# A change to a kernel

A Trainium2 kernel in raw Bass. Each change is traced through the code before it is run; then its result is given, and at the end why.

## The inputs

From the reference program:

~~~python
D_MODEL = 2048
BATCH = 1
SEQ = 256
DEPTH = 1
HEAD_DIM = 128
N_HEADS = 4
BRANCH_WIDTH = N_HEADS * HEAD_DIM
N_BRANCHES = 4
DIFF_DIM = HEAD_DIM // 2
IDX_HEADS = 16
IDX_DIM = 64
TOPK_MAX = 256
DILATED_CONFIGS = ((128, 1), (512, 4), (2048, 16))
N_BUCKETS = 32
MAX_DISTANCE = 2048
BLOCK_Q = 128
RMS_EPS = 1e-6
N_BIAS_HEADS = 3 * N_HEADS
QKV_COLS = 3 * BRANCH_WIDTH
IN_SIZES = (N_BRANCHES * BRANCH_WIDTH, N_BRANCHES * D_MODEL, QKV_COLS, IDX_HEADS * IDX_DIM,
            IDX_DIM, IDX_HEADS, QKV_COLS, N_HEADS, QKV_COLS, QKV_COLS)
IN_OFFSETS = tuple(int(o) for o in np.cumsum(IN_SIZES)[:-1])
N_IN = int(sum(IN_SIZES))
MIX_WIDTH = D_MODEL
GROUP_WIDTH = MIX_WIDTH // 4
N_HEADS_PER_MIXER = GROUP_WIDTH // HEAD_DIM
CHUNK = 128
SHORT_CONV = 3
CONFORMER_CONV = 31
POOL_WINDOWS = (2, 4, 8, 16)
POOL_GROUP = GROUP_WIDTH // len(POOL_WINDOWS)
D_FF = ((8 * D_MODEL // 3 + 255) // 256) * 256
PLE_DIM = 256
EPS = 1e-6
A_COLS = 2 * GROUP_WIDTH
def setup_inputs(seed=0):
    out = dict(first_inputs(seed))
    for name, value in second_inputs(seed + 1).items():
        if name != "x":
            out[name + "_2"] = value
    return out
def setup_inputs(seed=0):
    import zlib
    import numpy as np
    out = dict(_drawn_inputs(seed))
    spreads = {}
    factors = {'diff_lk1': 5.892,
     'diff_lq2': 6.225,
     'diff_subln_w': 3.534,
     'sgu_ln_g_2': 6.134,
     'sgu_ln_b_2': 33.152,
     'sgu_b_2': 4.474,
     'cf_conv_b_2': 5.005,
     'cf_ln_g_2': 3.726,
     'cf_ln_b_2': 8.0,
     'norm_ple_g_2': 34.9,
     'pool_scale_2': 3.158,
     'norm_ffn_g_2': 3.449}
    for name, (base, spread) in spreads.items():
        noise = np.random.default_rng([zlib.crc32(name.encode()), seed]).standard_normal(out[name].shape)
        drawn = base * np.exp(spread * noise) if base else spread * noise
        out[name] = jnp.asarray(drawn.astype(out[name].dtype))
    for name, factor in factors.items():
        out[name] = (out[name] * factor).astype(out[name].dtype)
    return out
~~~

## The kernel

This version passes the check below. Parts that the changes do not touch are left out, as marked.

~~~python
from contextlib import ExitStack
import numpy as np
import concourse.bass as bass
from concourse import mybir
F32 = mybir.dt.float32
F32R = mybir.dt.float32r
I32 = mybir.dt.int32
ACT = mybir.ActivationFunctionType
ALU = mybir.AluOpType
AX = mybir.AxisListType
NEG = -1.0e30
TAKEN = -3.0e38
EPS = 1e-6
R = 5
H = 4
# ... lines 16 to 18 left out
UNIT = 2048
# ... lines 20 to 24 left out
def rows(t, n):
    return bass.AP(t.tensor, t.offset, [[0, 128], [1, n]])
# ... lines 27 to 30 left out
def c4(ap):
    return ap.rearrange("p (c t) -> p c t", c=4)
class Group:
    def __init__(self, number, name, kind, W, cols, parts, first):
        self.number, self.name, self.kind, self.W, self.cols, self.parts = number, name, kind, W, cols, parts
        self.first, self.last = first, first + len(parts) - 1
        self.by_act = name[0] in ("narrow", "qi", "v", "q", "gate", "v2", "scc", "proj", "ple")
        self.freed = 0
K16 = [[(4 * q + k, 4 * q + k) for k in range(4)] for q in range(4)]
MIX_ORDER = (0, 3, 2, 1)
def plan(A):
    groups, units = [], []
# ... lines 43 to 83 left out
    freed = {True: 0, False: 0}
    for g in groups:
        freed[g.by_act] += 1
        g.freed = freed[g.by_act]
    return groups, units
def build_hybrid(nc, A, C, out, scratch):
    with ExitStack() as ctx:
        def sem(name):
            return ctx.enter_context(nc.semaphore(name))
        def sb(name, shape, dt=F32, where=None):
            return (where or ctx).enter_context(nc.sbuf_tensor(name, shape, dt))
        hi = [sb(f"hi{i}", [128, UNIT], F32R) for i in range(H)]
        raw, lo = [], []
# ... lines 97 to 100 left out
        XH = sb("XH", [128, 16, 256], F32R)
        XL = sb("XL", [128, 16, 256], F32R)
# ... lines 103 to 105 left out
        TR = sb("TR", [128, 256])
# ... lines 107 to 111 left out
        def small(n):
            nsm[0] += n
            assert nsm[0] <= 440
            return SM[:, nsm[0] - n:nsm[0]]
        ONE = TR[:, 128:256]
# ... lines 117 to 121 left out
        with ExitStack() as p1:
# ... lines 123 to 129 left out
            QI = sb("QI", [128, 8, 256], F32, p1)
# ... lines 131 to 147 left out
        with ExitStack() as p2:
            MH = sb("MH", [128, 16, 256], F32R, p2)
            ML = sb("ML", [128, 16, 256], F32R, p2)
            X = sb("X", [128, 2, 2048], F32, p2)
            FW = sb("FW", [128, 2048], F32, p2)
        with ExitStack() as p3:
            HP = sb("HP", [128, 4, 288], F32, p3)
            CA = sb("CA", [128, 4, 256], F32, p3)
            CB = sb("CB", [128, 4, 256], F32, p3)
            ST = sb("ST", [128, 3, 256], F32, p3)
            B = sb("B", [128, 4, 1024], F32, p3)
            sb("pad", [128, 1024 * 8 - 1152 - 2048 - 768 - 4096], F32, p3)
            sb("Xagain", [128, 2, 2048], F32, p3)
            B4 = sb("B4", [128, 1088], F32, p3)
            B5 = sb("B5", [128, 1088], F32, p3)
            SW = sb("SW", [128, 4, 128], F32, p3)
# ... lines 164 to 170 stand in the diff
            THF = sb("THF", [128, 1024], F32, p4)
            PP = sb("PP", [128, 2, 256], F32, p4)
            PH = sb("PH", [128, 2, 256], F32R, p4)
            PL = sb("PL", [128, 2, 256], F32R, p4)
            sb("pad4", [128, 8192 - 3072 - 1536], F32, p4)
            sb("Xlast", [128, 2, 2048], F32, p4)
            PJ = sb("PJ", [128, 2, 2048], F32, p4)
        with ExitStack() as p5:
            FG = sb("FG", [128, 2048], F32, p5)
# ... lines 180 to 185 left out
        psA = ctx.enter_context(nc.psum_tensor("psA", [128, 2, 1024], F32))
        psB = ctx.enter_context(nc.psum_tensor("psB", [128, 2, 1024], F32))
        L = [psB[:, 0, 0:384], psB[:, 0, 512:896]]
        PT = psB[:, 1, 0:384]
        OB = psB[:, 1, 512:768]
        JK = psB[:, 0, 0:512]
        quads = [c4(x) for x in (psA[:, 0, :], psA[:, 1, :], psB[:, 0, :], psB[:, 1, :])]
        SPREAD = psB[:, 1, 0:64].rearrange("p (t c) -> p t c", t=2)
        FB, ssp, NW, rx, w0 = small(4), small(4), small(16), small(2), small(2)
        rh, rw, rq, rd, rback = small(2), small(2), small(2), small(2), small(2)
        SUB, lam, pr, s2 = small(1), small(1), small(2), small(2)
        WI, FF, m8 = small(32), small(8), small(16)
# ... lines 198 to 204 stand in the diff
        WI2 = WI.rearrange("p (t c) -> p t c", t=2)
        ls2 = ls.rearrange("p (t c) -> p t c", t=2)
        raw_landed = [sem(f"raw_landed{i}") for i in range(R)]
        hi_made, lo_made, unit_done = sem("hi_made"), sem("lo_made"), sem("unit_done")
        first_landed = [sem(f"first_landed{i}") for i in range(4)]
        first_high, first_low = sem("first_high"), sem("first_low")
        bank_act, bank_dve = sem("bank_act"), sem("bank_dve")
        act_step, dve_step = sem("act_step"), sem("dve_step")
        x_landed = [sem(f"x_landed{i}") for i in range(4)]
        id_landed, vr_landed, rb_landed, oh_landed, fc_landed = [sem(n + "_landed") for n in ("id", "vr", "rb", "oh", "fc")]
        rb_filled, zeros_made, squares_made, rx_made = sem("rb_filled"), sem("zeros_made"), sem("squares_made"), sem("rx_made")
        rd_made, rx_spread, rx_copied, ki_made = sem("rd_made"), sem("rx_spread"), sem("rx_copied"), sem("ki_made")
        nw_turned, nw_made, x_turned, xh_made, xl_made = [sem(n) for n in ("nw_turned", "nw_made", "x_turned", "xh_made", "xl_made")]
        vec_turned, vec_made, sub_made = sem("vec_turned"), sem("vec_made"), sem("sub_made")
        bias_dotted, bias_made, bias_out, bt_landed = [sem(n) for n in ("bias_dotted", "bias_made", "bias_out", "bt_landed")]
        z_tanh = sem("z_tanh")
        spread_done, wi_made, ff_made = sem("spread_done"), sem("wi_made"), sem("ff_made")
        lam_dot, lam_exp = sem("lam_dot"), sem("lam_exp")
        index_dotted, relu_made, index_added = sem("index_dotted"), sem("relu_made"), sem("index_added")
        softlog_made, ls_made, cum_dotted, cq_made = [sem(n) for n in ("softlog_made", "ls_made", "cum_dotted", "cq_made")]
        lsb_made, cum2_dotted, nm_made = sem("lsb_made"), sem("cum2_dotted"), sem("nm_made")
        logits_dotted, logits_read, max_made, exp_made = [sem(n) for n in ("logits_dotted", "logits_read", "max_made", "exp_made")]
        probs_turned, probs_copied, comb_made = sem("probs_turned"), sem("probs_copied"), sem("comb_made")
        values_dotted, heads_read, subsq_made, diff_scaled = [sem(n) for n in ("values_dotted", "heads_read", "subsq_made", "diff_scaled")]
        flip_turned, flip_high, flip_low = sem("flip_turned"), sem("flip_high"), sem("flip_low")
        merged_made, fw_landed = sem("merged_made"), sem("fw_landed")
        xr_landed = [sem(f"xr_landed{i}") for i in range(4)]
        ss1_made, h_made, ss2_made, ss3_made, ss4_made, ss5_made = [sem(n) for n in (
            "ss1_made", "h_made", "ss2_made", "ss3_made", "ss4_made", "ss5_made")]
        srd_made, sb_dotted, sb_made = sem("srd_made"), sem("sb_dotted"), sem("sb_made")
        ln_landed, bs_landed, pw_landed, sw_landed = [sem(n + "_landed") for n in ("ln", "bs", "pw", "sw")]
        sw_turned, sw_made = sem("sw_turned"), sem("sw_made")
        cf_tanh, conv_taps, cm_dotted, cm_made, ca_centered, cv_squared = [sem(n) for n in (
            "cf_tanh", "conv_taps", "cm_dotted", "cm_made", "ca_centered", "cv_squared")]
        var_dotted, ca_normed, cn_tanh, cn_made = [sem(n) for n in ("var_dotted", "ca_normed", "cn_tanh", "cn_made")]
        gelu_sq, gelu_in, gelu_th = sem("gelu_sq"), sem("gelu_in"), sem("gelu_th")
        sgu_mean, sgu_sq, sgu_scale, sgu_norm, sgu_v_made = [sem(n) for n in (
            "sgu_mean", "sgu_sq", "sgu_scale", "sgu_norm", "sgu_v_made")]
        spatial_dotted, sgu_made, pool_ready, pool_dotted = [sem(n) for n in (
            "spatial_dotted", "sgu_made", "pool_ready", "pool_dotted")]
        mix_high, mix_low, short_taps = sem("mix_high"), sem("mix_low"), sem("short_taps")
        ffn_scales, p_landed, p_turned, ph_made, pt_made = [sem(n) for n in (
# ... lines 247 to 253 stand in the diff
        landed, total_landed = [], [0] * R
        for u, (g, _) in enumerate(units):
            total_landed[u % R] += 0 if u == 0 else 32 if g.kind == "narrow" or not isinstance(g.cols, (int, type(None))) else 16
            landed.append(total_landed[u % R])
        def freed(name):
            return named[name].freed
        def done(name):
            return named[name].last + 1
        def bank(g):
            return psA[:, g.number % 2, :]
        MERGED, FIRST, SECOND, HIDDEN, THIRD = 4, 8, 12, 16, 27
# ... lines 265 to 269 left out
        MERGE = {95 + 20 * f: f for f in range(4)}
        TURN1 = {160 + 4 * f: f for f in range(4)}
        TURN2 = {208 + 4 * f: f for f in range(4)}
        TURN3 = {347 + 3 * f: f for f in range(4)}
# ... lines 274 to 279 stand in the diff
            return [(h, c) for h in range(4) for c in range(2)] if b == 2 else [(h, 0) for h in range(4)]
        def turn_of(b, i):
            if b == 2:
                return ((i - 3) // 2, 2) if i in (3, 5, 7, 9) else None
# ... lines 284 to 296 left out
        outv = out[0].rearrange("(t p) n -> p t n", p=128)
        xv = A["x"][0].rearrange("(t p) n -> p t n", p=128)
        def sync_program(e):
            def input_half(c):
                for t in range(2):
                    s = slice(1024 * c, 1024 * c + 1024)
                    e.dma_start(X0[:, t, s], A["x"][0, 128 * t:128 * t + 128, s]).then_inc(x_landed[2 * t + c], 16)
            input_half(0)
# ... lines 305 to 315 stand in the diff
                places = [(g.cols, 512)] if isinstance(g.cols, int) else [(c, 256) for c in g.cols or ()]
                if g.kind == "narrow":
                    places = [(12800, 80), (14416, 4)]
                width = sum(n for _, n in places)
                dst = raw[slot][:, 0:nk * width].rearrange("p (k n) -> p k n", k=nk)
                if u >= R:
                    e.wait_ge(unit_done, u - R + 1)
                at = 0
# ... lines 324 to 334 stand in the diff
                             (VR[72:76, :], vec("cf_ln_b_2")), (VR[76:80, :], vec("pool_scale_2")),
                             (VR[80:81, :], A["diff_subln_w"]),
                             (VR[81:93, :], A["sc_conv_w_2"].rearrange("a j (r c) -> (a j r) c", c=128)),
                             (CR[:, :], A["cf_conv_w_2"].rearrange("a j (r c) -> (a j r) c", c=128)),
# ... lines 339 to 341 left out
            e.dma_start(RB[0:32, :], A["rel_bias"]).then_inc(rb_landed, 16)
            for dst, src in ((OH[0:33, :, :], C["c_oh"]), (CM[:, :], C["c_cm"]), (FB, rows(A["fox_b_f"], 4)),
                             (LQ[:, 0:64], rows(A["diff_lq1"], 64)), (LQ[:, 64:128], rows(A["diff_lk1"], 64)),
# ... lines 345 to 353 left out
            for f in range(4):
                e.dma_start(cols(f), xv[:, :, 512 * f:512 * f + 512]).then_inc(xr_landed[f], 16)
                if f == 0:
                    e.dma_start(FW[:, :], rows(A["final_norm_w"], 2048)).then_inc(fw_landed, 16)
            e.wait_ge(unit_done, done(("out", 3)))
# ... lines 359 to 365 stand in the diff
            e.wait_ge(unit_done, done(("out2", 3)))
            e.dma_start(PP[:, :, :], A["p_2"][0, 0].rearrange("(t p) c -> p t c", p=128)).then_inc(p_landed, 16)
            e.wait_ge(unit_done, done(("down", 11)))
            e.dma_start(FG[:, :], rows(A["final_norm_g_2"], 2048)).then_inc(fg_landed, 16)
        def tensor_program(e):
            def three(dst, A2, B2, first, last):
                e.matmul(dst, A2[0], B2[0], start=first, stop=False, skip_group_check=True)
                e.matmul(dst, A2[0], B2[1], start=False, stop=False, skip_group_check=True)
                return e.matmul(dst, A2[1], B2[0], start=False, stop=last, skip_group_check=True)
# ... lines 375 to 382 left out
            def await_operand(g, i):
# ... lines 384 to 388 left out
                elif name == "branch":
                    e.wait_ge(flip_low, n % 4 + 1)
                elif name == "out":
                    e.wait_ge(flip_low, MERGED + i + 1)
                elif name in ("cf", "v2", "u2", "zd", "scc", "sch", "bg"):
                    e.wait_ge(flip_low, FIRST + i + 1)
                elif name == "out2":
                    e.wait_ge(mix_low, i + 1)
                elif name in ("fg", "fu"):
                    e.wait_ge(flip_low, SECOND + i + 1)
                elif name == "down":
                    e.wait_ge(flip_low, HIDDEN + 4 * (n // 4) + i + 1)
                elif name == "proj":
                    e.wait_ge(pt_made, 1)
                else:
                    e.wait_ge(flip_low, THIRD + i + 1)
            def unit(u):
                g, i = units[u]
                hh, ll, ps = hi[u % H], lo[u % R], bank(g)
                AH, AL = operand(g.name[0])
                part = g.parts[i]
                if u:
                    e.wait_ge(lo_made, u + 1)
                await_operand(g, i)
                if i == 0 and g.number >= 2:
                    before = groups[g.number - 2]
                    e.wait_ge(bank_act if before.by_act else bank_dve, before.freed)
                for j, (_, kb) in enumerate(part):
                    first = i == 0 and j == 0
# ... lines 418 to 420 left out
                    elif u == 0:
                        e.wait_ge(lo_made, 1)
                    if g.kind == "narrow":
                        c = slice(84 * j, 84 * j + 84)
                        x = three(ps[0:84, 0:256], (hh[:, c], ll[:, c]), (AH[:, kb, :], AL[:, kb, :]), first, last)
                    elif g.kind == "N":
                        c = slice(512 * j, 512 * j + 512)
                        for t in range(2):
                            s = slice(128 * t, 128 * t + 128)
                            x = three(ps[:, 512 * t:512 * t + 512], (AH[:, kb, s], AL[:, kb, s]), (hh[:, c], ll[:, c]), first, last)
                    else:
                        for c in range(4):
                            s = slice(512 * j + 128 * c, 512 * j + 128 * c + 128)
# ... lines 434 to 439 stand in the diff
                    for t in range(2):
                        x = e.transpose(ps[:, k, 128 * t:128 * t + 128], src(t, k), ID[:, :])
                x.then_inc(flip_turned, 1)
            def turn_x(half):
# ... lines 444 to 453 left out
            def vectors():
# ... lines 455 to 457 left out
                e.transpose(psB[:, 1, 512:636], CR[:, :], ID[0:124, 0:124]).then_inc(vec_turned, 1)
            def biases():
# ... lines 460 to 463 left out
                e.matmul(psB[0:4, 0, 512:896], RB[:, 8:12], OH[0:33, 1, :], start=True, stop=True).then_inc(bias_dotted, 1)
            def spread():
                e.wait_ge(bank_act, freed(("narrow", 0)))
# ... lines 467 to 470 left out
                e.matmul(psB[64:128, 0, 0:256], ID[0:64, 0:64], KI[0:64, :], start=True, stop=True).then_inc(spread_done, 1)
            def index_head(h):
                o, b, i = 64 * (h % 2), h // 2, h % 2
                if h == 0:
                    e.wait_ge(bank_act, freed(("qi", 1)))
# ... lines 476 to 479 left out
                e.matmul(L[i][:, 256:384], QI[o:o + 64, b, 0:128], KI[o:o + 64, 0:128], start=True, stop=True).then_inc(index_dotted, 1)
# ... lines 481 to 496 left out
            def attend(b, i):
# ... lines 498 to 526 left out
                if i < len(jobs(b)):
# ... lines 528 to 530 left out
                    if i == 0:
                        e.wait_ge(bank_act, freed(("q", b)))
                        e.wait_ge(bank_dve, freed(("k", b)))
                    if i < 2 and b == 0:
                        e.wait_ge(nm_made, 4)
                    elif i < 2:
                        e.wait_ge(flip_low, b)
# ... lines 538 to 548 left out
            def merge(f):
                src = MG[f % 2].rearrange("p (t n) -> p t n", t=2)
                e.wait_ge(merged_made, f + 1)
                e.wait_ge(flip_low, MERGED + f)
                flip(lambda t, k: src[:, t, 128 * k:128 * k + 128], 1)
            def turn_h(n, f):
                e.wait_ge(flip_low, n)
                flip(lambda t, k: X[:, t, 512 * f + 128 * k:512 * f + 128 * k + 128], 1)
            def spatial():
# ... lines 558 to 570 stand in the diff
                    x = e.matmul(dst, ONE, src[:, c, :], start=c == 0, stop=c == 3)
                x.then_inc(counted, 1)
            def side(u):
                if u == 1:
                    turn_x(1)
                if u == 6:
# ... lines 577 to 579 left out
                    e.matmul(psB[:, 0, 0:256], ONE, RD[:, :], start=True, stop=True).then_inc(rx_spread, 1)
# ... lines 581 to 596 left out
                if u == 172:
                    e.wait_ge(srd_made, 1)
                    e.wait_ge(ss2_made, 4)
                    e.matmul(psB[:, 0, 0:256], ONE, ST[:, 0, :], start=True, stop=True).then_inc(sb_dotted, 1)
# ... lines 601 to 613 left out
                if u == 197:
# ... lines 615 to 617 left out
                    e.wait_ge(sgu_made, 1)
# ... lines 619 to 624 left out
                if u in TURN2:
                    e.wait_ge(bank_dve, freed(("out2", TURN2[u])))
# ... lines 627 to 635 left out
                if u in TURNH:
                    j = TURNH[u]
                    e.wait_ge(bank_dve, freed(("fu", j)))
                    e.wait_ge(flip_low, HIDDEN + j)
                    flip(lambda t, k: HB[:, t, 128 * k:128 * k + 128], 1)
                if u in TURN3:
                    e.wait_ge(bank_dve, freed(("down", 8 + TURN3[u])))
                    turn_h(THIRD + TURN3[u], TURN3[u])
            e.wait_ge(zeros_made, 1)
            for _ in range(WARM):
                e.matmul(psA[:, 0, 0:256], QI[:, 0, 0:128], QI[:, 0, :], start=True, stop=True)
# ... lines 647 to 657 stand in the diff
                steps[0] += 1
                x.then_inc(act_step, 1)
                e.wait_ge(act_step, steps[0])
            def split(u):
                g, i = units[u]
                m = 672 if g.kind == "narrow" else 512 * len(g.parts[i])
                e.wait_ge(raw_landed[u % R], landed[u])
                if u >= H:
                    e.wait_ge(unit_done, u - H + 1)
                e.activation(hi[u % H][:, 0:m], raw[u % R][:, 0:m], ACT.Copy).then_inc(hi_made, 1)
            def first_split():
                for k in range(4):
                    s = slice(512 * k, 512 * k + 512)
                    e.wait_ge(first_landed[k], 16)
                    e.activation(hi[0][:, s], raw[0][:, s], ACT.Copy).then_inc(first_high if k < 3 else hi_made, 1)
            def high(n, dst, pair, scale):
                ps = c4(psB[:, pair, :])
                e.wait_ge(flip_turned, n + 1)
                if isinstance(scale, float):
                    e.activation(dst, ps, ACT.Copy, scale=scale).then_inc(flip_high, 1)
# ... lines 678 to 681 left out
            def squares(f, src, dst, made):
                fs = slice(512 * f, 512 * f + 512)
                if f:
                    e.wait_ge(made, f)
                finish(e.activation(JK, src[:, 0, fs], ACT.Square, accum_out=dst[:, f:f + 1]))
                e.activation(JK, src[:, 1, fs], ACT.Square, accum_out=dst[:, 4 + f:5 + f]).then_inc(made, 1)
            def input_squares(half):
                for t in range(2):
                    n = 2 * half + t
                    e.wait_ge(x_landed[2 * t + half], 16)
                    if n:
                        e.wait_ge(squares_made, n)
                    e.activation(flat(YN[:, :, :]), X0[:, t, 1024 * half:1024 * half + 1024], ACT.Square,
                                 accum_out=ssp[:, 2 * t + half:2 * t + half + 1]).then_inc(squares_made, 1)
            def turn_x(f):
# ... lines 697 to 704 stand in the diff
                    hs = slice(128 * h, 128 * h + 128)
                    e.wait_ge(values_dotted, HEAD0[b] + h + 1)
                    if h == 0:
                        e.wait_ge(flip_turned, 2)
                    for t in range(2):
                        ob = OB[:, 128 * t:128 * t + 128]
                        e.activation(YN[:, t, hs], ob, ACT.Copy)
                        if h or t:
                            e.wait_ge(subsq_made, 2 * h + t)
                        e.activation(JQ, ob, ACT.Square, accum_out=ssd[:, 4 * t + h:4 * t + h + 1]).then_inc(subsq_made, 1)
                turn = turn_of(b, i)
                if turn:
# ... lines 717 to 721 left out
                    e.activation(PS[:, h % 2, :], PT, ACT.Copy).then_inc(probs_copied, 1)
                if i < len(jobs(b)):
# ... lines 724 to 739 left out
                    for a, s in HALVES:
                        m = 2 * i + a
                        e.wait_ge(max_made, 2 * job + a + 1)
                        e.activation(PB[:, at, s], LB[:, k, s], ACT.Exp, bias=nm[:, m:m + 1],
                                     accum_out=sm[:, m:m + 1]).then_inc(exp_made, 1)
# ... lines 745 to 870 left out
            def post(g):
# ... lines 872 to 899 left out
                elif name == "gate":
                    e.wait_ge(unit_done, g.last + 1)
                    e.wait_ge(flip_low, 3 if n == 0 else 4)
                    if n >= 2:
                        e.wait_ge(bank_dve, freed(("branch", n - 2)))
                    e.activation(THG[n % 2][:, 0:512], ps[:, 0:512], ACT.Tanh, scale=rh[:, 0:1])
                    e.activation(THG[n % 2][:, 512:1024], ps[:, 512:1024], ACT.Tanh, scale=rh[:, 1:2]).then_inc(bank_act, 1)
                elif name == "out":
                    e.wait_ge(bank_dve, g.freed)
# ... lines 909 to 913 left out
                elif name == "v2":
                    e.wait_ge(unit_done, g.last + 1)
                    e.wait_ge(srd_made, 1)
                    e.activation(B[:, 0, 0:512], ps[:, 0:512], ACT.Copy, scale=sr[:, 0:1])
                    e.activation(B[:, 0, 512:1024], ps[:, 512:1024], ACT.Copy, scale=sr[:, 1:2]).then_inc(bank_act, 1)
# ... lines 919 to 921 left out
                elif name == "bg":
                    e.wait_ge(bank_dve, g.freed)
                    part_high(c4(B[:, 3, :]), 1, 1.0)
                elif name == "out2":
                    e.wait_ge(bank_dve, g.freed)
                    squares(n, X, ss3, ss3_made)
                elif name == "fg":
                    e.wait_ge(unit_done, g.last + 1)
                    e.wait_ge(ffn_scales, 1)
                    if n:
                        e.wait_ge(bank_dve, freed(("fg", n - 1)))
                    e.activation(THF[:, 0:512], ps[:, 0:512], ACT.Tanh, scale=hr2[:, 0:1])
                    e.activation(THF[:, 512:1024], ps[:, 512:1024], ACT.Tanh, scale=hr2[:, 1:2]).then_inc(fg_tanh, 1)
                elif name == "down" and n >= 8:
                    e.wait_ge(bank_dve, g.freed)
                    squares(n - 8, X, ss4, ss4_made)
# ... lines 938 to 944 stand in the diff
                    if n:
                        e.wait_ge(ple_sum, 2 * n)
                    e.activation(THF[:, 0:512], ps[:, 0:512], ACT.Tanh, scale=hr3[:, 0:1]).then_inc(ple_tanh, 1)
                    e.activation(THF[:, 512:1024], ps[:, 512:1024], ACT.Tanh, scale=hr3[:, 1:2]).then_inc(bank_act, 1)
                    e.wait_ge(ple_sum, 2 * n + 1)
                    if n:
                        e.wait_ge(ss5_made, n)
                    finish(e.activation(JK, X[:, 0, fs], ACT.Square, accum_out=ss5[:, n:n + 1]))
                    e.wait_ge(ple_sum, 2 * n + 2)
                    e.activation(JK, X[:, 1, fs], ACT.Square, accum_out=ss5[:, 4 + n:5 + n]).then_inc(ss5_made, 1)
# ... lines 955 to 957 left out
            e.activation(NW, psB[:, 1, 1008:1024], ACT.Copy).then_inc(nw_made, 1)
# ... lines 959 to 963 left out
            for u in range(n_units):
                side(u)
                if 0 < u < n_units - AHEAD:
                    split(u + AHEAD)
# ... lines 968 to 996 stand in the diff
                finish(e.tensor_reduce(dst, src.rearrange("p (t f) -> p t f", t=2), AX.X, ALU.add))
            def split(u):
                g, i = units[u]
                m = 672 if g.kind == "narrow" else 512 * len(g.parts[i])
                e.wait_ge(hi_made, u + 1)
                e.tensor_tensor(lo[u % R][:, 0:m], raw[u % R][:, 0:m], hi[u % H][:, 0:m].bitcast(F32),
                                ALU.subtract).then_inc(lo_made, 1)
            def low(n, dst, dstH, pair, scale):
                ps, dH = c4(psB[:, pair, :]), dstH.bitcast(F32)
                e.wait_ge(flip_high, n + 1)
                if isinstance(scale, float):
                    e.scalar_tensor_tensor(out=dst, in0=ps, scalar=scale, in1=dH, op0=ALU.mult,
                                           op1=ALU.subtract).then_inc(flip_low, 1)
                else:
# ... lines 1011 to 1013 left out
                    x.then_inc(flip_low, 1)
# ... lines 1015 to 1029 left out
            def first_split():
                for k in range(4):
                    s = slice(512 * k, 512 * k + 512)
                    if k < 3:
                        e.wait_ge(first_high, k + 1)
                    else:
                        e.wait_ge(hi_made, 1)
# ... lines 1037 to 1045 stand in the diff
            def lambda_dots():
                q4 = LQ.rearrange("p (c x d) -> p c x d", c=2, x=2)
                w = LB[:, 0, 0:128].rearrange("p (c d) -> p c d", c=2)
                e.wait_ge(oh_landed, 7 * 16)
                e.wait_ge(bias_dotted, 1)
                finish(e.tensor_tensor(w, q4[:, :, 0, :], q4[:, :, 1, :], ALU.mult))
                e.tensor_reduce(s2, w, AX.X, ALU.add).then_inc(lam_dot, 1)
                e.wait_ge(lam_exp, 1)
                finish(e.scalar_tensor_tensor(out=lam, in0=pr[:, 1:2], scalar=-0.2, in1=pr[:, 0:1],
                                              op0=ALU.add, op1=ALU.subtract))
# ... lines 1056 to 1072 left out
            def forget_head(h):
# ... lines 1074 to 1077 left out
                e.tensor_scalar(lsb[:, 128:256], ONE, ls2[:, 1, h:h + 1], None, ALU.mult).then_inc(lsb_made, 1)
# ... lines 1079 to 1082 left out
                e.scalar_tensor_tensor(out=NM[:, h, 256:384], in0=L[i][:, 0:128], scalar=cq[:, h:h + 1],
                                       in1=rev(CM[:, :], 127, 128), op0=ALU.subtract, op1=ALU.subtract).then_inc(nm_made, 1)
# ... lines 1085 to 1214 left out
            def side(u):
                z2 = B[:, 0, :].rearrange("p (t n) -> p t n", t=2)
# ... lines 1217 to 1373 left out
            def post(g):
                name, n = g.name
                ps = bank(g)
                if name == "z":
                    z = Z2[:, n % 2, :, :].rearrange("p t n -> p (t n)")
                    e.wait_ge(z_tanh, n + 1)
                    e.scalar_tensor_tensor(out=z, in0=z, scalar=1.0, in1=ps, op0=ALU.add, op1=ALU.mult).then_inc(bank_dve, 1)
                elif name == "k":
                    if n:
                        e.wait_ge(logits_dotted, JOB0[n])
                    e.wait_ge(unit_done, g.last + 1)
                    e.wait_ge(rx_copied, 1)
                    e.tensor_tensor(KT[:, :, :], c4(ps), over(RX[:, :], 4), ALU.mult).then_inc(bank_dve, 1)
                elif name == "branch":
                    f, b = n // 4, n % 4
                    m = MG[f % 2]
                    e.wait_ge(unit_done, g.last + 1)
                    e.wait_ge(bank_act, freed(("gate", n)))
                    e.wait_ge(flip_turned, 3 if n == 0 else 4 if f < 2 else MERGED + f - 1)
                    e.scalar_tensor_tensor(out=TM[:, :] if b else m, in0=THG[n % 2], scalar=1.0, in1=ps, op0=ALU.add,
                                           op1=ALU.mult).then_inc(bank_dve, 1)
                    e.wait_ge(bank_dve, g.freed)
                    if b == 3:
                        e.tensor_tensor(m, m, TM[:, :], ALU.add).then_inc(merged_made, 1)
                    elif b:
                        finish(e.tensor_tensor(m, m, TM[:, :], ALU.add))
                elif name == "out":
                    e.wait_ge(unit_done, g.last + 1)
                    e.wait_ge(xr_landed[n], 16)
                    e.tensor_tensor(cols(n), cols(n), ps.rearrange("p (t n) -> p t n", t=2), ALU.add).then_inc(bank_dve, 1)
# ... lines 1404 to 1406 left out
                elif name == "cf":
                    cs = slice(2 * n, 2 * n + 2)
                    e.wait_ge(unit_done, g.last + 1)
                    e.wait_ge(sb_made, 1)
                    e.tensor_tensor(CA[:, cs, :], c4(ps)[:, 0:2, :], over(SB[:, :], 2), ALU.mult)
                    e.tensor_tensor(CB[:, cs, :], c4(ps)[:, 2:4, :], over(SB[:, :], 2), ALU.mult).then_inc(bank_dve, 1)
                elif name == "u2":
                    e.wait_ge(unit_done, g.last + 1)
                    e.tensor_tensor(c4(B[:, 3, :]), c4(ps), over(SB[:, :], 4), ALU.mult).then_inc(bank_dve, 1)
                elif name == "zd":
                    e.memset(PA[:, :, 0:16], 0.0)
                    e.wait_ge(unit_done, g.last + 1)
# ... lines 1419 to 1426 stand in the diff
                    e.wait_ge(bank_act, freed(("scc", 0)))
                    e.tensor_tensor(SCt[:, :, 2:258], c4(ps), c4(B[:, 0, :]), ALU.mult).then_inc(bank_dve, 1)
                elif name == "bg":
                    t = c4(B[:, 3, :])
                    e.wait_ge(unit_done, g.last + 1)
                    e.tensor_tensor(t, c4(ps), c4(B[:, 2, :]), ALU.mult).then_inc(bank_dve, 1)
                    part_low(t, 1, 1.0, 4)
                elif name == "out2":
                    e.wait_ge(unit_done, g.last + 1)
# ... lines 1436 to 1439 left out
                    x.then_inc(bank_dve, 1)
                elif name == "fg":
                    e.wait_ge(fg_tanh, n + 1)
                    e.scalar_tensor_tensor(out=GA[:, :], in0=THF[:, :], scalar=1.0, in1=ps, op0=ALU.add,
                                           op1=ALU.mult).then_inc(bank_dve, 1)
                elif name == "fu":
                    e.wait_ge(unit_done, g.last + 1)
                    e.wait_ge(bank_dve, freed(("fg", n)))
# ... lines 1448 to 1451 left out
                                                   in1=GA[:, 512 * t:512 * t + 512], op0=ALU.mult, op1=ALU.mult)
                    x.then_inc(bank_dve, 1)
                elif name == "down":
                    f = n % 4
# ... lines 1456 to 1462 stand in the diff
                        if t:
                            e.wait_ge(bank_act, g.freed)
                        else:
                            e.wait_ge(ple_tanh, n + 1)
                        finish(e.scalar_tensor_tensor(out=th, in0=th, scalar=1.0, in1=PJ[:, t, fs], op0=ALU.add, op1=ALU.mult))
                        e.scalar_tensor_tensor(out=X[:, t, fs], in0=th, scalar=0.5, in1=X[:, t, fs], op0=ALU.mult,
                                               op1=ALU.add).then_inc(ple_sum, 1)
                    e.wait_ge(ple_sum, 2 * n + 2)
                    e.wait_ge(fg_landed, 16)
                    finish(e.tensor_tensor(PJ[:, :, fs], cols(n), over(FG[:, fs], 2), ALU.mult))
            e.memset(RB[:, :], 1.0).then_inc(rb_filled, 1)
            e.memset(QI[:, 0:4, :], 0.0).then_inc(zeros_made, 1)
# ... lines 1475 to 1478 left out
            for u in range(n_units):
                side(u)
                if 0 < u < n_units - AHEAD:
                    split(u + AHEAD)
# ... lines 1483 to 1494 stand in the diff
                sync_program(e)
            @block.scalar
            def _(e):
                scalar_program(e)
            @block.vector
            def _(e):
                vector_program(e)
            @block.tensor
            def _(e):
                tensor_program(e)
            @block.gpsimd
            def _(e):
# ... lines 1507 to 1556 left out
~~~

## The check

Each version is built for the chip and then run in the instruction-level simulator with its race detector on. The run must end, and the outputs must be finite and agree with the reference within bounds. A version can fail by a data race, a semaphore race, a deadlock, NaN or inf, wrong values, a read of memory that it has not written, or a refusal by the build. The simulator fills memory that was never written with NaN and refuses most reads of bytes that still belong to an earlier tile. The race detector takes semaphore waits and drains, with what follows from them, as order. Queue order serves between TensorE's matmuls and transposes, except in the row-tile case below; on another engine it does not order a compute instruction's write after an earlier compute instruction's read, whatever the distance. It also counts as data races, when nothing orders them, two engines on one PSUM bank and 32-partition quadrant, reads included; two matmuls from different row tiles of one tiling mode into one bank and quadrant; and two Pool instructions in which different Q7 cores both read or both write the same 16 partitions, the cores being counted from each operand's start partition. A wait on an engine's compute instruction covers its earlier compute instructions. Most reads of SBUF or PSUM bytes last written under another tensor's name are refused, padding included.

## Change 1, to the kernel above

~~~diff
--- before.py
+++ after.py
@@ -164,7 +164,7 @@
             PW = sb("PW", [128, 4, 128], F32, p3)
             LG = sb("LG", [128, 2, 512], F32, p3)
             SB = sb("SB", [128, 256], F32, p3)
-            BS = sb("BS", [1, 512], F32, p3)
+            BS = sb("BS", [128, 512], F32, p3)
         with ExitStack() as p4:
             GA = sb("GA", [128, 1024], F32, p4)
             HB = sb("HB", [128, 2, 512], F32, p4)
@@ -198,7 +198,7 @@
         ex, ls, cq = small(8), small(8), small(8)
         nm, sm, ri = small(16), small(16), small(16)
         ssd, rsd, wd = small(8), small(8), small(8)
-        ss1, ss2, ss3, ss4, ss5 = small(8), small(8), small(8), small(8), small(8)
+        ss1, ss2, ss3, ss4, ss5 = small(8), small(8), small(8), small(8), small(9)
         r1, sr, v2, w2_, rr_, hr2, r2h, hr3, r5 = [small(2) for _ in range(9)]
         gm, gv, gy, gw = small(8), small(8), small(8), small(8)
         FC = small(64)
@@ -247,7 +247,8 @@
             "ffn_scales", "p_landed", "p_turned", "ph_made", "pt_made")]
         fg_tanh, ple_scale, ple_tanh, ple_sum, fg_landed = [sem(n) for n in (
             "fg_tanh", "ple_scale", "ple_tanh", "ple_sum", "fg_landed")]
-        r5_made, scaled_act, scaled_dve, out_stored = [sem(n) for n in ("r5_made", "scaled_act", "scaled_dve", "out_stored")]
+        half_done, r5_made, scaled_act, scaled_dve, out_stored = [sem(n) for n in (
+            "half_done", "r5_made", "scaled_act", "scaled_dve", "out_stored")]
         groups, units = plan(A)
         n_units = len(units)
         named = {g.name: g for g in groups}
@@ -274,6 +275,7 @@
         TURNH = {named[("fu", j)].last + 2: j for j in range(11)}
         TAPS = [(j, c) for j in range(31) for c in range(2)]
         CONV = {177 + 9 * h + i: (h, TAPS[2 + CHUNK * i if i else 0:2 + CHUNK * i + CHUNK]) for h in range(2) for i in range(9)}
+        LAST = ((0, 0, 512), (1, 0, 256), (1, 256, 256))
         KINDS = ("dsa", "fox", "diff", "dil")
         JOB0, HEAD0 = (0, 4, 8, 16), (0, 4, 8, 12)
         def jobs(b):
@@ -305,11 +307,10 @@
             w = A["w_in"][0].rearrange("(k p) n -> p k n", p=128)
             for k in range(4):
                 e.dma_start(raw[0][:, 512 * k:512 * k + 512], w[:, k, 11776:12288]).then_inc(first_landed[k], 16)
+            input_half(1)
             for u, (g, i) in enumerate(units):
                 if u == 0:
                     continue
-                if u == 2:
-                    input_half(1)
                 slot, part = u % R, g.parts[i]
                 k0, nk = part[0][0], len(part)
                 w = g.W.rearrange("(k p) n -> p k n", p=128)[:, k0:k0 + nk, :]
@@ -324,11 +325,14 @@
                 for c, n in places:
                     e.dma_start(dst[:, :, at:at + n], w[:, :, c:c + n]).then_inc(raw_landed[slot], 16)
                     at += n
-            for n, (t, c) in enumerate(((0, 1024), (1, 0), (1, 1024))):
-                e.wait_ge(scaled_dve, n + 1)
-                e.dma_start(outv[:, t, c:c + 1024], PJ[:, t, c:c + 1024]).then_inc(out_stored, 16)
-            e.wait_ge(out_stored, 64)
+            for t in range(2):
+                for f in (3, 2):
+                    fs = slice(512 * f, 512 * f + 512)
+                    e.wait_ge(scaled_dve, 2 * t + 4 - f)
+                    e.dma_start(outv[:, t, fs], PJ[:, t, fs]).then_inc(out_stored, 16)
+            e.wait_ge(out_stored, 8 * 16)
         def gpsimd_program(e):
+            e.wait_ge(unit_done, 1)
             for dst, src in ((VR[0:16, :], vec("norm_w")), (VR[16:32, :], vec("norm_mix_g_2")),
                              (VR[32:48, :], vec("norm_ffn_g_2")), (VR[48:64, :], vec("norm_ple_g_2")),
                              (VR[64:68, :], vec("cf_conv_b_2")), (VR[68:72, :], vec("cf_ln_g_2")),
@@ -359,7 +363,7 @@
             e.wait_ge(srd_made, 1)
             e.dma_start(LG[:, 0, :], rows(A["sgu_ln_g_2"], 512)).then_inc(ln_landed, 16)
             e.dma_start(LG[:, 1, :], rows(A["sgu_ln_b_2"], 512)).then_inc(ln_landed, 16)
-            e.dma_start(BS[:, :], A["sgu_b_2"].rearrange("a h t -> a (h t)")).then_inc(bs_landed, 16)
+            e.dma_start(BS[:, :], rows(A["sgu_b_2"], 512)).then_inc(bs_landed, 16)
             e.dma_start(PW[:, :, :], A["pool_w_2"][0].rearrange("g c d -> c g d")).then_inc(pw_landed, 16)
             e.dma_start(B[:, 1, 0:512].rearrange("p (h s) -> p h s", h=4),
                         A["sgu_w_2"][0].rearrange("h t s -> t h s")).then_inc(sw_landed, 16)
@@ -434,6 +438,26 @@
                             x = three(ps[:, 256 * c:256 * c + 256], (hh[:, s], ll[:, s]), (AH[:, kb, :], AL[:, kb, :]),
                                       first and c % 2 == 0, last)
                 x.then_inc(unit_done, 1)
+            def last_group():
+                g = groups[-1]
+                ps, before = bank(g), groups[-3]
+                e.wait_ge(bank_act if before.by_act else bank_dve, before.freed)
+                def part(i, t, c0, n):
+                    u, s = g.first + i, slice(128 * t, 128 * t + 128)
+                    hh, ll = hi[u % H], lo[u % R]
+                    e.wait_ge(lo_made, u + 1)
+                    e.wait_ge(flip_low, THIRD + i + 1)
+                    for j, (_, kb) in enumerate(g.parts[i]):
+                        c = slice(512 * j + c0, 512 * j + c0 + n)
+                        x = three(ps[:, 512 * t + c0:512 * t + c0 + n], (XH[:, kb, s], XL[:, kb, s]), (hh[:, c], ll[:, c]),
+                                  i == 0 and j == 0, i == 3 and j == 3)
+                    return x
+                part(0, 0, 0, 512)
+                part(0, 1, 0, 512)
+                for t, c0, n in ((0, 0, 512), (1, 0, 256), (1, 256, 256)):
+                    for i in range(1, 4):
+                        x = part(i, t, c0, n)
+                    x.then_inc(half_done, 1)
             def flip(src, pair):
                 ps = c4(psB[:, pair, :])
                 for k in range(4):
@@ -558,13 +582,11 @@
                 ps, z2 = c4(psB[:, 1, :]), B[:, 0, :].rearrange("p (t n) -> p t n", t=2)
                 e.wait_ge(sgu_v_made, 1)
                 e.wait_ge(sw_made, 1)
-                e.wait_ge(bs_landed, 16)
                 e.wait_ge(flip_low, FIRST + 4)
                 for h in range(4):
                     for t in range(2):
                         o = ps[:, h, 128 * t:128 * t + 128]
-                        e.matmul(o, z2[:, t, 128 * h:128 * h + 128], SW[:, h, :], start=True, stop=False)
-                        x = e.matmul(o, ONE[0:1, :], BS[0:1, 128 * h:128 * h + 128], start=False, stop=True)
+                        x = e.matmul(o, z2[:, t, 128 * h:128 * h + 128], SW[:, h, :], start=True, stop=True)
                 x.then_inc(spatial_dotted, 1)
             def channel_sum(dst, src, counted):
                 for c in range(4):
@@ -647,11 +669,14 @@
             e.wait_ge(id_landed, 32)
             e.transpose(psB[:, 1, 1008:1024], VN[:, :], ID[0:16, 0:16]).then_inc(nw_turned, 1)
             turn_x(0)
-            for u in range(n_units):
+            for _ in range(4):
+                e.matmul(psB[:, 0, 0:256], QI[:, 0, 0:128], QI[:, 0, :], start=True, stop=True)
+            for u in range(n_units - 4):
                 side(u)
                 unit(u)
                 if u == 193:
                     spatial()
+            last_group()
         def scalar_program(e):
             steps = [0]
             def finish(x):
@@ -697,8 +722,7 @@
                 e.wait_ge(x_turned, f + 1)
                 for k in range(4):
                     c = 4 * f + k
-                    x = e.activation(XH[:, c, :], quads[f][:, k, :], ACT.Copy, scale=NW[:, c:c + 1])
-                x.then_inc(xh_made, 1)
+                    e.activation(XH[:, c, :], quads[f][:, k, :], ACT.Copy, scale=NW[:, c:c + 1]).then_inc(xh_made, 1)
             def attend(b, i):
                 h = value_of(b, i)
                 if h is not None and b == 2:
@@ -938,7 +962,7 @@
                 elif name == "proj":
                     e.wait_ge(unit_done, g.last + 1)
                     e.activation(PJ[:, :, 512 * n:512 * n + 512], ps.rearrange("p (t n) -> p t n", t=2), ACT.Copy).then_inc(bank_act, 1)
-                elif name == "ple":
+                elif name == "ple" and n < 3:
                     fs = slice(512 * n, 512 * n + 512)
                     e.wait_ge(unit_done, g.last + 1)
                     e.wait_ge(ple_scale, 1)
@@ -968,29 +992,52 @@
                 g, i = units[u]
                 if u == g.last:
                     post(g)
-            e.wait_ge(r5_made, 1)
-            e.activation(PJ[:, 0, 0:1024], PJ[:, 0, 0:1024], ACT.Copy, scale=r5[:, 0:1]).then_inc(scaled_act, 1)
-            e.wait_ge(scaled_act, 1)
-            e.dma_start(outv[:, 0, 0:1024], PJ[:, 0, 0:1024]).then_inc(out_stored, 16)
+            ps = bank(groups[-1])
+            e.wait_ge(ple_sum, 6)
+            for m, (t, c, n) in enumerate(LAST):
+                ts = slice(512 * t + c, 512 * t + c + n)
+                e.wait_ge(half_done, m + 1)
+                e.activation(THF[:, ts], ps[:, ts], ACT.Tanh, scale=hr3[:, t:t + 1]).then_inc(ple_tanh, 1)
+                e.wait_ge(ple_sum, 7 + m)
+                e.wait_ge(ss5_made, 3 + m)
+                e.activation(JK[:, 0:n], X[:, t, 1536 + c:1536 + c + n], ACT.Square,
+                             accum_out=ss5[:, 3 + 4 * t + c // 256:4 + 4 * t + c // 256]).then_inc(ss5_made, 1)
+                if m == 1:
+                    continue
+                e.wait_ge(r5_made, t + 1)
+                for f in range(2):
+                    fs = slice(512 * f, 512 * f + 512)
+                    e.activation(PJ[:, t, fs], PJ[:, t, fs], ACT.Copy, scale=r5[:, t:t + 1]).then_inc(scaled_act, 1)
+                for f in range(2):
+                    fs = slice(512 * f, 512 * f + 512)
+                    e.wait_ge(scaled_act, 2 * t + f + 1)
+                    e.dma_start(outv[:, t, fs], PJ[:, t, fs]).then_inc(out_stored, 16)
         def vector_program(e):
             steps = [0]
             def finish(x):
                 steps[0] += 1
                 x.then_inc(dve_step, 1)
                 e.wait_ge(dve_step, steps[0])
-            def rsqrt(v, y, w, made=None):
+            def rsqrt(v, y, w):
                 yi = y.bitcast(I32)
                 finish(e.tensor_scalar(yi, v.bitcast(I32), 1, None, ALU.logical_shift_right))
                 finish(e.tensor_scalar(yi, yi, -1.0, float(0x5F3759DF), ALU.mult, ALU.add))
-                for n in range(3):
+                for _ in range(3):
                     finish(e.tensor_tensor(w, y, y, ALU.mult))
                     finish(e.scalar_tensor_tensor(out=w, in0=w, scalar=-0.5, in1=v, op0=ALU.mult, op1=ALU.mult))
-                    x = e.scalar_tensor_tensor(out=y, in0=w, scalar=1.5, in1=y, op0=ALU.add, op1=ALU.mult)
-                    if made and n == 2:
-                        x.then_inc(made, 1)
-                        e.wait_ge(made, 1)
-                    else:
+                    finish(e.scalar_tensor_tensor(out=y, in0=w, scalar=1.5, in1=y, op0=ALU.add, op1=ALU.mult))
+            def rsqrt_column(v, y, w, value):
+                yi = y.bitcast(I32)
+                finish(e.tensor_scalar(v, v, 0.5 / 2048, 0.5 * EPS, ALU.mult, ALU.add))
+                finish(e.tensor_scalar(yi, v.bitcast(I32), 1, None, ALU.logical_shift_right))
+                finish(e.tensor_scalar(yi, yi, -1.0, float(0x5F3759DF - (1 << 22) - (1 << 31)), ALU.mult, ALU.add))
+                for n in range(3):
+                    finish(e.scalar_tensor_tensor(out=w, in0=y, scalar=y, in1=v, op0=ALU.mult, op1=ALU.mult))
+                    x = e.scalar_tensor_tensor(out=y, in0=w, scalar=1.5, in1=y, op0=ALU.subtract, op1=ALU.mult)
+                    if n < 2:
                         finish(x)
+                x.then_inc(r5_made, 1)
+                e.wait_ge(r5_made, value)
             def mean_eps(v, n):
                 finish(e.tensor_scalar(v, v, 1.0 / n, EPS, ALU.mult, ALU.add))
             def row_sums(src, dst):
@@ -1037,9 +1084,9 @@
                     e.tensor_tensor(lo[0][:, s], raw[0][:, s], hi[0][:, s].bitcast(F32),
                                     ALU.subtract).then_inc(first_low if k < 3 else lo_made, 1)
             def turn_x(f):
-                e.wait_ge(xh_made, f + 1)
                 for k in range(4):
                     c = 4 * f + k
+                    e.wait_ge(xh_made, c + 1)
                     x = e.scalar_tensor_tensor(out=XL[:, c, :], in0=quads[f][:, k, :], scalar=NW[:, c:c + 1],
                                                in1=XH[:, c, :].bitcast(F32), op0=ALU.mult, op1=ALU.subtract)
                 x.then_inc(xl_made, 1)
@@ -1419,8 +1466,12 @@
                     e.tensor_tensor(PA[:, :, 16:272], c4(ps), over(SB[:, :], 4), ALU.mult).then_inc(bank_dve, 1)
                 elif name == "scc":
                     gelu_end(B[:, 3, :], B[:, 2, :], 2)
+                    ps, t4 = [x.rearrange("p (h t s) -> p h t s", h=4, t=2) for x in (psB[:, 1, :], B[:, 2, :])]
                     e.wait_ge(spatial_dotted, 1)
-                    e.tensor_tensor(B[:, 3, :], B[:, 3, :], psB[:, 1, :], ALU.mult).then_inc(sgu_made, 1)
+                    e.wait_ge(bs_landed, 16)
+                    e.tensor_tensor(t4[:, :, 0, :], ps[:, :, 0, :], c4(BS[:, :]), ALU.add)
+                    finish(e.tensor_tensor(t4[:, :, 1, :], ps[:, :, 1, :], c4(BS[:, :]), ALU.add))
+                    e.tensor_tensor(B[:, 3, :], B[:, 3, :], B[:, 2, :], ALU.mult).then_inc(sgu_made, 1)
                 elif name == "sch":
                     e.memset(SCt[:, :, 0:2], 0.0)
                     e.wait_ge(unit_done, g.last + 1)
@@ -1456,7 +1507,7 @@
                     e.wait_ge(unit_done, g.last + 1)
                     e.wait_ge(bank_dve, g.freed - 1)
                     e.tensor_tensor(cols(f), cols(f), ps.rearrange("p (t n) -> p t n", t=2), ALU.add).then_inc(bank_dve, 1)
-                elif name == "ple":
+                elif name == "ple" and n < 3:
                     fs = slice(512 * n, 512 * n + 512)
                     for t in range(2):
                         th = THF[:, 512 * t:512 * t + 512]
@@ -1483,12 +1534,22 @@
                 g, i = units[u]
                 if u == g.last:
                     post(g)
-            e.wait_ge(ss5_made, 4)
-            row_sums(ss5, v2)
-            mean_eps(v2, 2048)
-            rsqrt(v2, r5, w2_, r5_made)
-            for n, (t, c) in enumerate(((0, 1024), (1, 0), (1, 1024))):
-                e.tensor_scalar(PJ[:, t, c:c + 1024], PJ[:, t, c:c + 1024], r5[:, t:t + 1], None, ALU.mult).then_inc(scaled_dve, 1)
+            fs = slice(1536, 2048)
+            for m, (t, c, n) in enumerate(LAST):
+                th, v = THF[:, 512 * t + c:512 * t + c + n], v2[:, t:t + 1]
+                xs = slice(1536 + c, 1536 + c + n)
+                e.wait_ge(ple_tanh, 4 + m)
+                finish(e.scalar_tensor_tensor(out=th, in0=th, scalar=1.0, in1=PJ[:, t, xs], op0=ALU.add, op1=ALU.mult))
+                e.scalar_tensor_tensor(out=X[:, t, xs], in0=th, scalar=0.5, in1=X[:, t, xs], op0=ALU.mult,
+                                       op1=ALU.add).then_inc(ple_sum, 1)
+                if m == 1:
+                    continue
+                e.wait_ge(ss5_made, 4 + m)
+                finish(e.tensor_reduce(v, ss5[:, 4 * t:4 * t + 4 + t], AX.X, ALU.add))
+                rsqrt_column(v, r5[:, t:t + 1], w2_[:, t:t + 1], t + 1)
+                e.scalar_tensor_tensor(out=PJ[:, t, fs], in0=X[:, t, fs], scalar=r5[:, t:t + 1], in1=FG[:, fs], op0=ALU.mult,
+                                       op1=ALU.mult).then_inc(scaled_dve, 1)
+                e.tensor_scalar(PJ[:, t, 1024:1536], PJ[:, t, 1024:1536], r5[:, t:t + 1], None, ALU.mult).then_inc(scaled_dve, 1)
         with nc.Block() as block:
             @block.sync
             def _(e):
~~~

### Trace

1. Hunks, in order.
- `BS` grows from `[1, 512]` to `[128, 512]`. `ss5` becomes `small(9)`. Semaphore `half_done` and tuple `LAST` are new.
- Sync: `input_half(1)` moves ahead of unit 1. The output stores become four 512-column pieces, ending on `8 * 16`.
- Gpsimd: a leading `wait_ge(unit_done, 1)`, and `BS` is loaded by `rows`.
- Tensor: `last_group()` replaces the last four `unit` calls. `spatial` loses its bias matmul and its `bs_landed` wait. Four extra matmuls go into `psB[:, 0, 0:256]`.
- Scalar: `turn_x` increments `xh_made` per column block, and the final group gets its own tail.
- Vector: `rsqrt` loses `made`, `rsqrt_column` is new, `turn_x` waits per block, `scc` adds the bias, and a new tail is written.

2. `BS` space. The Bass pages say an allocation reserves its bytes on all 128 partitions, so `[1, 512]` already took 2 KiB. No growth follows. The load `rows(A["sgu_b_2"], 512)` has partition step 0 in the source and fills 128 x 512, still one increment of 16 on `bs_landed`.

3. `small(9)` adds one column under `nsm[0] <= 440`. The printed `small` calls then come to 351 columns, within that limit.

4. Output count. ACT issues two stores for t=0 and two for t=1; sync issues four. That is 8 x 16 = 128, matching the wait. Sync waits `2 * t + 4 - f`: f=3 gives 1, f=2 gives 2, then 3 and 4. DVE increments `scaled_dve` first for columns 1536:2048, then for 1024:1536, which is the same order.

5. Does `wait_ge(unit_done, 1)` on gpsimd close a cycle? Unit 0 needs `XH`, hence `NW`, hence `VN` and `ID` under `id_landed` 32. The printed gpsimd loads fill, among others, `VR`, `CR`, `RB`, `OH`, `CM`, `FB`, `LQ`; none of them fills `VN` or `ID`. The issuer of those two is in left-out lines, so no cycle is visible in print.

6. `last_group` writes `ps = psA[:, number % 2, :]`, 1024 fp32, which is two 2 KiB banks. Row half t=0 owns columns 0:512 and t=1 owns 512:1024. The calls `part(0, 0, 0, 512)` and `part(0, 1, 0, 512)` start both banks with j=0. Then i=1..3 run for (0,0,512), (1,0,256), (1,256,256), incrementing `half_done` to 1, 2, 3. Accumulation is sound: each start clears its own bank only once.

7. Does ACT read a bank that PE is still writing? At m=1 ACT does `e.wait_ge(half_done, 2)` and reads `ps[:, 512:768]`. After the increment to 2, PE goes straight on to `part(1..3, 1, 256, 256)`, writing `ps[:, 768:1024]`. Both ranges lie in the one bank 512:1024, on all 128 partitions. Between these parts PE waits only on `lo_made` and `flip_low`, and both last counts (`THIRD + 4` and the last unit's `lo_made`) were already met at i=3 of the t=0 pass. So no wait puts the third part after ACT's Tanh at m=1, and ACT waits only for 2, not 3. The PSUM page of the Trainium skill states that a TensorE write and a ScalarE read of one bank and quadrant at once collide even at disjoint columns. This is an unordered pair, a bank conflict.

8. Tail semaphores. `ple_tanh` stands at 3 after n=0..2, then goes to 4, 5, 6; DVE waits `4 + m`. `ple_sum` stands at 6 and goes to 7, 8, 9; ACT waits `7 + m`. `ss5_made` stands at 3 and goes to 4, 5, 6; ACT waits 3, 4, 5 and DVE waits 4 at m=0 and 6 at m=2. `r5_made` goes to 1, 2. The counts agree, and no cycle appears.

9. Columns of `ss5`: `3 + 4 * t + c // 256` gives 3, 7, 8. DVE sums 0:4 and then 4:9. Columns 4..6 come from n=0..2. All are written before they are read.

10. `rsqrt_column`: v is half the mean, 0.5 for mean 1. Its bits 0x3F000000 shifted right give 528482304. The constant is 1597463007 - 4194304 - 2147483648 = -554214945, so the sum is -1082697249, within int32, which reads as about -0.966. Each round computes `(w - 1.5) * y` and flips the sign: +, -, + after three rounds. The result is a positive value near 1, so the values hold.

11. `turn_x`, the per-block handover. ACT loops k=0..3 with `e.activation(XH[:, c, :], quads[f][:, k, :], ...).then_inc(xh_made, 1)` and no wait between k's. DVE does `e.wait_ge(xh_made, c + 1)` and then reads `quads[f][:, k, :]`. A quad is 1024 fp32, two banks; k=0 is columns 0:256 and k=1 is 256:512, the same bank. For f=0, k=0, DVE starts once `xh_made` is 1, while ACT is issuing its k=1 read of that bank. Is anything between them? ACT waits for nothing from DVE inside the loop, and DVE's wait covers only block c, not c+1.

12. Before the change DVE waited for `xh_made >= f + 1`, which came after ACT's k=3, so the whole quad was ACT-free. Now k=0 (DVE) against k=1 (ACT) share a bank in every quad, as do k=2 and k=3. The check counts two engines on one bank and quadrant, reads included. The pair is unordered on every schedule, and it occurs before unit 0 finishes.

13. `spatial` and `scc`. Each `o` now gets one matmul with start and stop. DVE waits `spatial_dotted` and `bs_landed` 16, then adds `c4(BS)` shaped (4, 128) to each t half, so the bias value is the same as the removed row-of-ones product. One input of each addition is PSUM, the other SBUF, which is legal. The `finish` on the second addition covers the first before the product reads `B[:, 2, :]`. Whether the hidden end of `gelu_end` orders its own reads of `B[:, 2, :]` is in left-out lines.

14. The four extra matmuls read `QI` after `zeros_made`, which covers blocks 0:4, and write `psB[:, 0, 0:256]`. They follow the turns of half 0 on the same queue. Which quads `turn_x(0)` fills on the tensor side is left out, so nothing more is drawn from them.

15. Weighing. Two PSUM bank conflicts stand on printed lines: in `turn_x`, ACT's read of block k+1 against DVE's read of block k, and in the tail, ACT's Tanh at m=1 against PE's third part. Both are unordered on every schedule; the first is met near the start of the kernel. The counts, the Newton steps and the bias move hold, and no deadlock shows in print. The forecast is a data race, first in `turn_x`.

Verdict before the run: it fails with a data race (chance of passing: 3 in 100).

### Result

The version failed with a data race.

~~~text
PsumBankConflict: PSUM bank conflict (core 0): DVE READ(psA) and the earlier Activation READ(psA) both use PSUM bank 0, partitions 0-31, and nothing orders them: the earlier instruction is Activation instruction #5 and engine DVE is only synchronized with Activation instructions through #4.
Prior Instruction I-822 : ACT Activation out=[dt.float32r@XH_set+256:[[4096, 128], [1, 256]]] in=[dt.float32@psA_set+256:[[2048, 128], [1, 256]], 0, dt.float32@SM_set+9:[[440, 128], [1, 1]], 0] func=ActivationFunctionType.Copy  update:S[xh_made]++1
Current Instruction I-2708 : DVE TensorScalarPtr wait:S[xh_made]>=1 out=[dt.float32r@XL_set:[[4096, 128], [1, 256]]] in=[dt.float32@psA_set:[[2048, 128], [1, 256]], dt.float32@SM_set+8:[[440, 128], [1, 1]], dt.float32@XH_set:[[4096, 128], [1, 256]]] op0=AluOpType.mult reverse0=False op1=AluOpType.subtract reverse1=False apply_transpose=False is_tensor_scalar_addr=False is_scalar_tensor_tensor=True is_tensor_tensor_scan=False negate_second_output=False 
  Fil
~~~

## Trying a fix

Step 11: I-822 is ACT's k=1 read of psA+256, I-2708 DVE's k=0 read under xh_made>=1. A repair can hold DVE until both blocks of a bank are copied. Step 7's tail conflict is mended too: at t=1 ACT needs half_done 3.

~~~diff
--- before.py
+++ after.py
@@ -997,5 +997,5 @@
             for m, (t, c, n) in enumerate(LAST):
                 ts = slice(512 * t + c, 512 * t + c + n)
-                e.wait_ge(half_done, m + 1)
+                e.wait_ge(half_done, 2 * t + 1)
                 e.activation(THF[:, ts], ps[:, ts], ACT.Tanh, scale=hr3[:, t:t + 1]).then_inc(ple_tanh, 1)
                 e.wait_ge(ple_sum, 7 + m)
@@ -1087,5 +1087,5 @@
                 for k in range(4):
                     c = 4 * f + k
-                    e.wait_ge(xh_made, c + 1)
+                    e.wait_ge(xh_made, c + 2 - c % 2)
                     x = e.scalar_tensor_tensor(out=XL[:, c, :], in0=quads[f][:, k, :], scalar=NW[:, c:c + 1],
                                                in1=XH[:, c, :].bitcast(F32), op0=ALU.mult, op1=ALU.subtract)
~~~

DVE's waits become 2, 2, 4, 4 up to 16, and ACT makes 16 increments, so each bank passes whole from ACT to DVE. In the tail ACT waits for 1, 3, 3 of PE's three increments, and PE waits for nothing from that tail, so no cycle arises. No space changes. The left-out readers of B[:, 2, :] and the side steps remain the risk of a second fault. Chance of passing: 82 in 100.

The patched version passed the check.

The run confirms that both patched waits pass the check together; neither was tested alone, and the patched version was not run on a chip. The `turn_x` wait cures its fault and keeps the two banks of a quad overlapping. The tail wait cures step 7's conflict but gives up overlapping the second piece's `Tanh` with PE's third part. If a bank is free, giving the third piece that bank from its first part on would be another way to mend the tail.

## Why change 1 failed

The deciding rule is the check's: two engines on one PSUM bank and quadrant conflict when nothing orders them, reads included. The Trainium skill's PSUM page agrees. Before the change each quad gave one increment, on block k=3, so DVE began only after Activation had left both banks. The same rule decides the tail, where one group's `unit_done` formerly covered every matmul into the bank before Activation read it.

A chip can be harmed where the reads overlap in time: that page reports that a ScalarE read with a VectorE read, disjoint columns too, raises an error, and that colliding readers mostly get wrong data.

The trace in hindsight. The forecast was right. Step 11 decided it, and step 12 correctly says why the old single increment per quad was safe.

Step 7's second conflict follows from the printed lines, but no run's message names it. The patched version removes it by making Activation wait for all three increments of `half_done` before it reads the second bank.

Steps 5, 13 and 14 left doubts on unprinted lines. The patched version keeps the lines they concern, so its pass settles them for the check: gpsimd's first wait, `gelu_end`, the four extra matmuls.

To carry over. When a handover between two engines at PSUM is made finer, check that every access by the other engine to the same 2 KiB bank and 32-partition quadrant is ordered before or after the access that the wait guards, not only the access to the block about to be read.
